# Two transformer layers with gated FFNs, spatial gating and compressed-key attention

A Trainium2 kernel in Tile, and a series of changes to it. Each change is traced through the code, then its result is given.

The kernel runs FFN, spatial gating and attention stages over 512 tokens of width 1024, with most fp32 matmul operands split into a high and a low float32r part and three matmuls for most products. A `Stream` object loads weight units from `wall` by DMA into `raw` tiles, splits them into a ring of `whi`/`wlo` tiles and hands them out through `take` and `free`. The activations stand in `xhi` and `xlo`, the intermediate rows in 24 slots of tag `slab`, and the sums in PSUM banks of tags `A` to `D`. In `nsa`, `merge` interleaves the score steps of block i, the value steps of block i - `LAG` and query fillers in code order. Dependencies between tiles are tracked from that code order, and a tile takes its slot at its first write.

## The inputs

The reference program's inputs, by name, type and shape:

~~~text
x: float32 [1, 512, 1024]
rel_table: float32 [32, 16]
ln_g: float32 [2, 3, 1024]
ln_b: float32 [2, 3, 1024]
ffn_w1: float32 [2, 2, 1024, 2816]
ffn_w3: float32 [2, 2, 1024, 2816]
ffn_w2: float32 [2, 2, 2816, 1024]
sgu_w_in: float32 [1, 1024, 4096]
sgu_ln_g: float32 [1, 2048]
sgu_ln_b: float32 [1, 2048]
sgu_w_s: float32 [1, 8, 128, 128]
sgu_b_s: float32 [1, 8, 128]
sgu_w_out: float32 [1, 2048, 1024]
kv_w: float32 [1024, 1536]
cmp_pe: float32 [2, 32, 64]
cmp_w1: float32 [2, 2048, 256]
cmp_b1: float32 [2, 256]
cmp_w2: float32 [2, 256, 64]
nsa_w_qg: float32 [1, 1024, 1072]
nsa_w_o: float32 [1, 1024, 1024]
~~~

## The kernel

This version passes the check below. Parts that the changes do not touch are left out, as marked.

~~~python
import itertools
import math
from contextlib import ExitStack
import concourse.bass as bass
import concourse.tile as tile
from concourse import mybir
from concourse.masks import make_identity
from concourse._compat import with_exitstack
F32 = mybir.dt.float32
F32R = mybir.dt.float32r
AF = mybir.ActivationFunctionType
ALU = mybir.AluOpType
PSUM = bass.MemoryType.PSUM
DRAM = bass.MemoryType.DRAM
P = 128
S = 512
D = 1024
NT = S // P
KD = D // P
FFN = 2816
NF = FFN // P
SGU_HALF = 2048
NSG = SGU_HALF // P
HEADS = 16
GROUPS = 4
HG = 4
DH = 64
NCMP = 31
PHI = 256
ALPHA = (2.0 * 2) ** 0.25
EPS = 1e-5
EPS_RES = EPS / (ALPHA * ALPHA)
NEG = -1e30
NREV = 640
NB = 5
NRAW = 3
NSUM = 4
NSLAB = 24
NPLAIN = 2
TAIL = 4
NLOC = 2
WARM = 10
LAG = 4
ORDER = ((0, 1, 3, 2), (0, 1, 3, 2), (0, 1, 3, 2), (0, 1, 2, 3))
FILL0 = (3, 3, 3, 3, 2, 2, 0, 0)
FILL = (2, 2, 2, 2, 2, 2, 2, 2)
TAGS = ("AA", "AA", "BB", "CD")
TURN = "BBD"
NK = 1
NU = 4
# ... lines 51 to 68 left out
):
    nc = tc.nc
    pool = lambda name, bufs, **kw: ctx.enter_context(tc.tile_pool(name=name, bufs=bufs, **kw))
    const = pool("const", 1)
    stream = pool("stream", NB)
    slabs = pool("slabs", 1)
    small = pool("small", 6)
    psum = pool("psum", 4, space=PSUM)
    dram = pool("dram", 1, space=DRAM)
    def bank(tag, name):
        return psum.tile([P, 512], F32, tag=tag, name=name, bufs={"A": 4, "B": 2, "C": 1, "D": 1}[tag])
    ident = const.tile([P, P], F32, name="ident")
    make_identity(nc, ident)
    half_neg = const.tile([P, 1], F32, name="half_neg")
    nc.vector.memset(half_neg, -0.5)
    x_sb = const.tile([P, NT, D], F32, name="x_sb")
    xhi = const.tile([P, 4, 4, 256], F32R, name="xhi")
    xlo = const.tile([P, 4, 4, 256], F32R, name="xlo")
    def slab(name):
        return slabs.tile([P, S], F32, tag="slab", name=name, bufs=NSLAB)
    def feat_rows(x, k, c0=0, c1=S):
        kb = k // 4
        if c1 - c0 == S:
            return x[:, kb::2, k % 4, :]
        j = c0 // 256
        return x[:, kb + 2 * j, k % 4, c0 - 256 * j:c1 - 256 * j]
    def split(hi, lo, src, sub=nc.vector):
        nc.scalar.activation(hi, src, AF.Copy)
        sub.tensor_tensor(lo, src, hi.bitcast(F32), op=ALU.subtract)
    class Stream:
        def __init__(self):
            self.unit = 0
            self.loads, self.jobs = [], []
            self.loaded, self.room, self.flip = 0, {0: NRAW, 1: NRAW, 2: NSUM}, 0
            self.cut = self.taken = self.freed = self.ring = 0
            self.raws, self.units, self.local, self.sums = {}, {}, {}, {}
            self.sums_pool, self.spare = None, []
        def loads_of(self, n, local=False, back=0):
            first = len(self.loads)
            at = self.unit - back
            for u in range(at, at + n):
                self.loads.append((u, 2 if local else self.flip))
                self.flip ^= not local
            self.unit = max(self.unit, at + n)
            return list(range(first, first + n))
        def plan(self, n):
            self.jobs += [("unit", i) for i in self.loads_of(n)]
        def plan_double(self):
            a, _, b, _ = self.loads_of(4)
            self.jobs += [("first", a), ("first", b), ("sum24", a), ("sum24", b), ("sum31", a), ("sum31", b),
                          ("last", a, b)]
        def plan_chunk(self):
            p11, p12 = self.loads_of(2), self.loads_of(2)
            p21, p22 = zip(*(self.loads_of(2, local=True) for _ in range(2)))
            again = [self.loads_of(1, back=3)[0], self.loads_of(1, back=1)[0]]
            each = lambda kind, of: [(kind, i) for i in of]
            self.jobs += each("keep", p11) + each("keep", p12)
            self.jobs += [("s2", *of) for of in zip(p11, p12, p21, p22)]
            self.jobs += each("unit", p22) + each("unit", p21) + each("unit", p12) + each("unit", again)
        def load(self, n=None):
            while self.loaded < (n or len(self.loads)):
                i = self.loaded
                u, kind = self.loads[i]
                if not self.room[kind] or (kind == 2 and self.sums_pool is None):
                    return
                self.room[kind] -= 1
                if kind == 2:
                    raw = self.sums_pool.tile([P, 1024], F32, tag="sum", name=f"raw{i}", bufs=NSUM)
                else:
                    raw = stream.tile([P, 1024], F32, tag=f"raw{kind}", name=f"raw{i}", bufs=NRAW)
                self.raws[i] = raw
                self.loaded += 1
                if i >= 4:
                    nc.sync.dma_start(raw, wall[u])
        def retire(self, i):
            del self.raws[i]
            self.room[self.loads[i][1]] += 1
        def mark(self, first, n, pool):
            for i in range(first, first + n):
                assert i >= self.cut
                self.local[i] = pool, n
        def prepare(self, i, hi, lo):
            kind, *of = self.jobs[i]
            u = of[0]
            if kind == "unit":
                if i < 4:
                    for k in range(2):
                        sl = slice(k * 512, k * 512 + 512)
                        split(hi[:, sl], lo[:, sl], self.raws[u][:, sl])
                        split_x(2 * i + k)
                else:
                    split(hi, lo, self.raws[u])
                self.retire(u)
                return
            half = lambda t, h: t[:, h * 512:(h + 1) * 512]
            if kind in ("first", "keep"):
                split(hi, lo, self.raws[u])
            elif kind == "s2":
                r11, r12, r21, r22 = (self.raws[j] for j in of)
                for o, a, b in ((r22, r21, r22), (r21, r11, r21), (r11, r11, r22), (r12, r12, r11)):
                    nc.vector.tensor_tensor(o, a, b, op=ALU.add)
                split(hi, lo, r11)
                self.retire(u)
            elif kind == "sum24":
                a11, a12, a22, a21 = (half(self.raws[u + n], h) for n in range(2) for h in range(2))
                s31, s24 = self.spare.pop() if self.spare else self.new_sums()
                nc.vector.tensor_tensor(half(s31, 1), a22, a21, op=ALU.add)
                nc.vector.tensor_tensor(half(s24, 0), a11, half(s31, 1), op=ALU.add)
                nc.vector.tensor_tensor(half(s24, 1), a12, half(s24, 0), op=ALU.add)
                nc.vector.tensor_tensor(half(s31, 0), a11, a21, op=ALU.add)
                self.sums[u] = s31
                self.retire(u)
# ... lines 181 to 187 left out
        def new_sums(self):
            return [self.sums_pool.tile([P, 1024], F32, tag="sum", name=f"sum{n}", bufs=NSUM) for n in (31, 24)]
        def pump(self, n=NB):
            while self.cut < len(self.jobs) and (self.cut in self.local or self.ring < n):
# ... lines 192 to 198 left out
                hi = src.tile([P, 1024], F32R, tag="whi", name=f"whi{i}", bufs=bufs)
                lo = src.tile([P, 1024], F32R, tag="wlo", name=f"wlo{i}", bufs=bufs)
# ... lines 201 to 203 left out
                self.load()
        def take(self):
            i = self.taken
            self.taken += 1
            return self.units.pop(i)
        def free(self, n=1):
            for _ in range(n):
                if self.freed not in self.local:
                    self.ring -= 1
                self.freed += 1
            self.pump()
    ws = Stream()
    def three(ps, pairs, first, last):
        n = len(pairs)
        for i, ((ah, al), (bh, bl)) in enumerate(pairs):
            nc.tensor.matmul(ps, ah, bh, start=first and i == 0, stop=False)
            nc.tensor.matmul(ps, ah, bl, start=False, stop=False)
            nc.tensor.matmul(ps, al, bh, start=False, stop=last and i == n - 1)
    def feat(ps, w, c0=0, c1=S):
        hi = w[0].rearrange("p (k m) -> p k m", k=KD)
        lo = w[1].rearrange("p (k m) -> p k m", k=KD)
        out = ps[:, c0:c1]
        if c1 - c0 == S:
            out = out.rearrange("p (j n) -> p j n", j=2)
        three(out, [((hi[:, k, :], lo[:, k, :]), (feat_rows(xhi, k, c0, c1), feat_rows(xlo, k, c0, c1)))
                    for k in range(KD)], True, True)
    def halves(name):
        units = [ws.take() for _ in range(4)]
        pss = [bank("A", name) for _ in range(4)]
        for c0 in (0, 256):
            for w, ps in zip(units, pss):
                feat(ps, w, c0, c0 + 256)
                if c0:
                    ws.free()
        return pss
    def tokmajor(ps, units, t):
        c0, c1 = t * P, (t + 1) * P
        for u, (hi, lo) in enumerate(units):
            h2 = hi.rearrange("p (k m) -> p k m", k=2)
            l2 = lo.rearrange("p (k m) -> p k m", k=2)
            three(ps, [((feat_rows(xhi, 2 * u + k, c0, c1), feat_rows(xlo, 2 * u + k, c0, c1)),
                        (h2[:, k, :], l2[:, k, :])) for k in range(2)], u == 0, u == 3)
    def rstd_of(var, eps):
        ve = small.tile([P, 1], F32, tag="ve", name="ve")
        nc.vector.tensor_scalar(ve, var, eps, None, op0=ALU.add)
        rs = small.tile([P, 1], F32, tag="rs", name="rs")
        nc.gpsimd.tensor_tensor(rs, ve, half_neg, op=ALU.pow)
        return rs
    def load_ln(src):
        gb = []
        for i in range(4):
            t = slab(f"gb{i}")
            nc.sync.dma_start(t, bass.AP(tensor=src.tensor, offset=src.offset + i * 512, ap=[[0, P], [1, 512]]))
            gb.append(t)
        return gb
    kept = {}
    def ln_tile(t, acc, c, gb, last, keep):
        st = small.tile([P, 2, 6], F32, tag="st", name="st")
# ... lines 262 to 266 left out
        mv = small.tile([P, 2], F32, tag="mv", name="mv")
# ... lines 268 to 280 left out
        for h in range(2):
# ... lines 282 to 288 left out
            if keep:
                x = slab(f"xf{t}{h}")
                nc.scalar.activation(x, pt, AF.Copy)
                kept[b, t % 2] = x.rearrange("p (k m) -> p k m", k=4)
    def down(n, rows, c, src, own=None, last=False, keep=False):
        acc = [[bank(TAGS[t][h], f"acc{t}{h}") for h in range(2)] for t in range(NT)]
        def step(t, j, a, w, halves=(0, 1)):
            s, e = j == 0, j == n - 1
            ahi, alo = a(t)
            for i, (st, mv) in enumerate(((ahi, w[0]), (ahi, w[1]), (alo, w[0]))):
                for h in halves:
                    nc.tensor.matmul(acc[t][h], st, mv[:, h * 512:(h + 1) * 512], start=s and i == 0,
                                     stop=e and i == 2)
        if own is not None:
            ws.mark(ws.taken + n - NLOC, NLOC, own)
        nxt = rows(0)
        for j in range(n - TAIL):
            a, w = nxt, ws.take()
            nxt = rows(j + 1)
            for t in range(NT):
                step(t, j, a, w)
            ws.free()
        gb = load_ln(src)
        tail = []
        for j in range(n - TAIL, n):
            tail.append((j, nxt, ws.take()))
            if j + 1 < n:
                nxt = rows(j + 1)
        for t in range(NT):
            for h in range(2):
                for j, a, w in tail:
                    step(t, j, a, w, (h,))
            if t == NT - 1:
                ws.free(TAIL)
            ln_tile(t, acc[t], c, gb, last, keep)
    def early_row(tile):
        hi, lo = (slab("s0").bitcast(F32R) for _ in range(2))
        split(hi, lo, tile)
        return hi, lo
    def split_rows(pool, tiles, first):
        def rows(j):
            if j == 0:
                hi, lo = first
            else:
                hi = pool.tile([P, S], F32R, tag="shi", name="shi", bufs=TAIL + 2)
                lo = pool.tile([P, S], F32R, tag="slo", name="slo", bufs=TAIL + 2)
                split(hi, lo, tiles[j])
            return lambda t: (hi[:, t * P:(t + 1) * P], lo[:, t * P:(t + 1) * P])
        return rows
    def plan_ffn():
        ws.plan(2 * NPLAIN)
        for _ in range((NF - NPLAIN) // 2):
            ws.plan_double()
        ws.plan(NF)
    def plan_sgu():
        ws.plan(4)
        ws.plan_chunk()
        ws.plan_chunk()
        ws.plan(2)
        ws.plan_double()
        ws.plan_double()
        ws.plan(2 + NSG)
    def combos(x, fp, own=False, later=False):
        new = lambda n: [fp.tile([P, 4, 256], F32R, tag=f"x{n}{h}", name=f"x{n}{h}", bufs=1) for h in ("hi", "lo")]
        t2, t1, t3 = new("t2"), new("t1"), new("t3")
        own4 = new("t4") if own else None
        t4, then = [], []
        for e in range(2):
            cs = slice(e * P, e * P + P)
            b11, b21, b12, b22 = (x(b, e) for b in range(4))
            s1, s2, s3, s4 = (slab(f"t{n}").rearrange("p (k m) -> p k m", k=4) for n in range(4))
            def begin():
                nc.vector.tensor_tensor(s1, b11, b12, op=ALU.subtract)
                nc.vector.scalar_tensor_tensor(s2, s1, -1.0, b22, op0=ALU.mult, op1=ALU.subtract)
                split(t2[0][:, :, cs], t2[1][:, :, cs], s2)
            def second(cs=cs, s1=s1):
                split(t1[0][:, :, cs], t1[1][:, :, cs], s1)
            def rest(cs=cs, b12=b12, b21=b21, b22=b22, s2=s2, s3=s3, s4=s4):
                nc.vector.tensor_tensor(s3, b22, b12, op=ALU.subtract)
                split(t3[0][:, :, cs], t3[1][:, :, cs], s3)
                nc.vector.scalar_tensor_tensor(s4, s2, -1.0, b21, op0=ALU.mult, op1=ALU.subtract)
                if own:
                    split(own4[0][:, :, cs], own4[1][:, :, cs], s4)
            begin()
            if later:
                then += [second, rest]
            else:
                second()
                rest()
            if not own:
                t4.append(lambda s4=s4, cs=cs: split(xhi[:, 2, :, cs], xlo[:, 2, :, cs], s4))
        return (t1, t2, t3, own4 or t4) + ((then,) if later else ())
    def double(x, out):
        first = [ws.take() for _ in range(2)]
        s24 = [ws.take() for _ in range(2)]
        half = lambda u, h: [a[:, h * 512:(h + 1) * 512].rearrange("p (k m) -> p k m", k=4) for a in u]
        pp = [bank("A", f"p{s}")[:, :256] for s in range(2)]
        qq = [bank("B", f"q{s}")[:, :256] for s in range(2)]
        rr = [bank("CD"[s], f"r{s}")[:, :256] for s in range(2)]
        rows1, rows2, second_half, first_half = zip(*(out(s) for s in range(2)))
        tmp = [(r[:, :256], r[:, 256:], c) for r, c in zip(rows1, rows2)]
        def product(ps, w, b, start):
            for k in range(4):
                for i, (st, mv) in enumerate(((0, 0), (0, 1), (1, 0))):
                    nc.tensor.matmul(ps, w[st][:, k, :], b[mv][:, k, :], start=start and k == 0 and i == 0,
                                     stop=k == 3 and i == 2, skip_group_check=True)
        for s in range(2):
            product(pp[s], half(first[s], 0), x["b11"], True)
# ... lines 397 to 418 left out
        for s in range(2):
            product(pp[s], half(last, s), x["t4"], False)
            first_half[s](pp[s])
        ws.free()
    def blocks_of(t1, t2, t3):
        blk = lambda b: (xhi[:, b], xlo[:, b])
        return dict(b11=blk(0), b21=blk(1), b22=blk(3), t1=t1, t2=t2, t3=t3, t4=blk(2))
    def ffn(idx, last=False, first=False, keep=False):
        hts = []
        def gate(f, pa, pb):
            h = slab(f"h{f}")
            nc.scalar.activation(h, pa, AF.Silu)
            nc.vector.tensor_tensor(h, h, pb, op=ALU.mult)
            hts.append(h)
        with tc.tile_pool(name=f"up{idx}", bufs=2, reuse_waits="tile") as fp:
            ws.sums_pool = fp
            ws.spare.append(ws.new_sums())
            if not first:
                pss = halves("pab")
                x32 = lambda b, e: kept.pop((b, e))
                t1, t2, t3, t4, then = combos(x32, fp, later=True)
                for f in then[::2]:
                    f()
                gate(0, pss[0], pss[1])
                gate(1, pss[2], pss[3])
                for f in then[1::2]:
                    f()
            else:
                x32 = lambda b, e: xf[:, 4 * (b % 2):4 * (b % 2) + 4, 256 * (b // 2) + e * P:256 * (b // 2) + e * P + P]
                pss = [bank(tag, "pab") for tag in "AACD"]
                for k in range(KD):
                    if k % 2 == 0:
                        w = [a.rearrange("p (k f m) -> p k f m", k=2, f=4) for a in ws.take()]
                    for f in range(4):
                        out = pss[f].rearrange("p (j n) -> p j n", j=2)
                        xk = feat_rows(xhi, k), feat_rows(xlo, k)
                        for i, (st, mv) in enumerate(((0, 0), (0, 1), (1, 0))):
                            nc.tensor.matmul(out, w[st][:, k % 2, f, :], xk[mv], start=k == 0 and i == 0,
                                             stop=k == KD - 1 and i == 2)
                    if k % 2:
                        ws.free()
                    if k == 1:
                        t1, t2, t3, t4, then = combos(x32, fp, later=True)
                    elif k == 5:
                        for f in then:
                            f()
                gate(0, pss[0], pss[1])
                gate(1, pss[2], pss[3])
            for f in t4:
                f()
            x = blocks_of(t1, t2, t3)
            def gated(_):
                tmp = fp.tile([P, 768], F32, tag="tmp", name="tmp", bufs=4)
                h = slab(f"h{len(hts)}")
                hts.append(h)
                def first_half(ps):
                    nc.scalar.activation(h[:, :256], ps, AF.Silu, scale=-1.0)
                    nc.vector.tensor_tensor(h, h, tmp[:, :512], op=ALU.mult)
                return (tmp[:, :512], tmp[:, 512:],
                        lambda: nc.scalar.activation(h[:, 256:], tmp[:, 512:], AF.Silu, scale=-1.0), first_half)
            while len(hts) < NF:
                double(x, gated)
                if first and len(hts) == 4:
                    for t in range(NT):
                        nc.sync.dma_start(x_sb[:, t, :], x_tok[t])
            ws.sums_pool = None
        with tc.tile_pool(name=f"dn{idx}", bufs=2, reuse_waits="tile") as fp:
            down(NF, split_rows(fp, hts, early_row(hts[0])), 0.5 / ALPHA, lnp[idx], fp, last, keep)
    def sgu(idx):
        us = [None] * NSG
        with tc.tile_pool(name="sgu", bufs=2, reuse_waits="tile") as sp:
# ... lines 490 to 494 left out
            wst = sp.tile([P, 8, P], F32, tag="wst", name="wst", bufs=1)
# ... lines 496 to 499 left out
            bst = sp.tile([P, 8, P], F32, tag="bst", name="bst", bufs=1)
            nc.sync.dma_start(bst, bass.AP(tensor=b_s.tensor, offset=b_s.offset, ap=[[0, P], [1, 8 * P]]))
            gb = sp.tile([P, 2, NSG], F32, tag="gb", name="gbf", bufs=1)
# ... lines 503 to 505 left out
            stats = sp.tile([P, NT, 4, 6], F32, tag="stats", name="stats", bufs=1)
            v = [[None] * NT for _ in range(4)]
            mvs = []
            def product(ps, b, start):
                w = [[a.rearrange("p (k c) -> p k c", k=2) for a in ws.take()] for _ in range(2)]
                for e in range(2):
                    for k in range(4):
                        cs = slice(e * P, e * P + P)
                        for i, (st, mv) in enumerate(((0, 0), (0, 1), (1, 0))):
                            nc.tensor.matmul(ps[e], b[st][:, k, cs], w[k // 2][mv][:, k % 2, :],
                                             start=start and k == 0 and i == 0, stop=k == 3 and i == 2,
                                             skip_group_check=True)
                ws.free(2)
            def new(c, t):
                v[c][t] = slab(f"v{c}{t}")
                return v[c][t]
            def done(c, t, src, scale=1.0):
                nc.scalar.activation(v[c][t], src, AF.Gelu, scale=scale)
                nc.vector.bn_stats(stats[:, t, c, :], v[c][t])
            def plus(c, t, ps):
                nc.vector.tensor_tensor(v[c][t], v[c][t], ps, op=ALU.add)
# ... lines 527 to 555 left out
            ones = small.tile([P, P], F32, tag="ones", name="ones", bufs=1)
# ... lines 557 to 563 left out
            for t in range(NT):
                mv = small.tile([P, 2], F32, tag="mvv", name="mvv", bufs=NT)
                nc.vector.bn_aggr(mv, stats[:, t, :, :])
                rs = rstd_of(mv[:, 1:2], EPS)
                nb = small.tile([P, 1], F32, tag="nb", name="nb", bufs=NT)
                nc.vector.scalar_tensor_tensor(nb, mv[:, 0:1], -1.0, rs, op0=ALU.mult, op1=ALU.mult)
                mvs.append((rs, nb))
            def normal(c):
                for t in range(NT):
                    nc.scalar.activation(v[c][t], v[c][t], AF.Identity, scale=mvs[t][0], bias=mvs[t][1])
            def mixed(j, m):
# ... lines 575 to 579 left out
                b = sp.tile([P, P], F32, tag="b", name="b")
# ... lines 581 to 586 left out
            def mix(j):
                m = mixed(j, sp.tile([P, S], F32, tag="m", name="m", bufs=1))
                nc.vector.tensor_tensor(us[j], us[j], m, op=ALU.mult)
            def plain(j):
                ps = bank("A", "pu")
                feat(ps, ws.take())
                ws.free()
                us[j] = slab(f"u{j}")
                nc.scalar.activation(us[j], ps, AF.Gelu)
            def pair(j):
                def out(s):
                    a, b = us[j + 2 * s], us[j + 2 * s + 1] = slab(f"u{j + 2 * s}"), slab(f"u{j + 2 * s + 1}")
                    def first_half(ps):
                        nc.scalar.activation(b[:, :256], ps, AF.Gelu, scale=-1.0)
                        nc.scalar.activation(a, a, AF.Gelu)
                    return a, b[:, 256:], lambda: nc.scalar.activation(b[:, 256:], b[:, 256:], AF.Gelu,
                                                                       scale=-1.0), first_half
                double(x, out)
# ... lines 605 to 624 left out
        with tc.tile_pool(name="dnsgu", bufs=2, reuse_waits="tile") as sp:
            down(NSG, split_rows(sp, us, first), 1.0 / ALPHA, lnp[idx], sp, keep=True)
    v_dr = dram.tile([P, NT, 1024], F32, name="v_dr")
    k_dr = dram.tile([2, 2, 2, P, S], F32, name="k_dr")
    rev_dr = dram.tile([HEADS, NREV], F32, name="rev_dr")
    skew_dr = [dram.tile([P, NREV], F32, name=f"skew_dr{h}") for h in range(HEADS)]
    kc, vc = [], []
    def rel_bias(kp):
        rl = small.tile([32, HEADS], F32, tag="rl", name="rl", bufs=1)
        nc.sync.dma_start(rl, rel)
        oh = kp.tile([P, D], F32, tag="cw", name="oh", bufs=4)
# ... lines 636 to 638 left out
        rv = kp.tile([P, D], F32, tag="cw", name="rv", bufs=4)
# ... lines 640 to 646 left out
    def shared_kv():
        kvc = pool("kvc", 1)
        kc.extend(kvc.tile([P, GROUPS, 32], F32R, name=f"kc{i}") for i in range(2))
        vc.append(kvc.tile([P, GROUPS, 2, DH], F32R, name="vc"))
        with tc.tile_pool(name="kv", bufs=2, reuse_waits="tile") as kp:
            pe = kp.tile([P, 2, 2, 16], F32, tag="pe", name="pe", bufs=1)
            nc.sync.dma_start(pe, cmp_pe)
            b1 = kp.tile([P, 2, 2], F32, tag="b1", name="b1", bufs=1)
            nc.sync.dma_start(b1, cmp_b1)
            w2 = kp.tile([P, 2, 2, P], F32, tag="w2", name="w2", bufs=1)
# ... lines 657 to 659 left out
            for t in range(NT):
                ps = bank("A", "pv")
                tokmajor(ps, us, t)
                vv = kp.tile([P, 8, 2, DH], F32R, tag="vv", name="vv")
# ... lines 664 to 668 left out
            for kv in range(2):
                fl = kp.tile([P, 16, GROUPS, NCMP], F32, tag="fl", name="fl")
# ... lines 671 to 685 left out
            for br in range(2):
                for gp in range(2):
# ... lines 688 to 690 left out
                    hi = kp.tile([P, 512], F32R, tag="hi", name="khi")
                    lo = kp.tile([P, 512], F32R, tag="lo", name="klo")
# ... lines 693 to 696 left out
            for kv in range(2):
                flat = fls[kv].rearrange("p j g n -> p j (g n)")
                pss = [bank("B", "ph"), bank("B", "ph")]
                for q in range(4):
                    cw = kp.tile([P, D], F32, tag="cw", name="cw", bufs=4)
# ... lines 702 to 708 left out
                for m in range(2):
                    hd = kp.tile([P, NC4], F32, tag="hd", name="hd", bufs=4)
# ... lines 711 to 726 left out
    def nsa(idx):
        with tc.tile_pool(name="nsa", bufs=2, reuse_waits="tile") as ap:
            qs = [None] * HEADS
            def queries(j, ps):
                for e in range(2):
                    r, o = slice(e * DH, e * DH + DH), slice(DH - e * DH, P - e * DH)
                    q = ap.tile([P, S], F32R, tag="qs", name=f"qs{2 * j + e}", bufs=8)
                    nc.scalar.activation(q[r, :], ps[r, :], AF.Copy, scale=DH ** -0.5)
                    nc.vector.scalar_tensor_tensor(q[o, :], ps[r, :], DH ** -0.5, q[r, :].bitcast(F32),
                                                   op0=ALU.mult, op1=ALU.subtract)
                    qs[2 * j + e] = q
# ... lines 738 to 748 left out
            gates = ap.tile([P, 3, HEADS, NT], F32, tag="gates", name="gates", bufs=1)
# ... lines 750 to 759 left out
            def load_group(g):
                gp, r0 = g // 2, (g % 2) * DH
                ks, vt, ub = [], [], []
                for hh in range(HG):
                    u = ap.tile([P, S], F32, tag=f"u{hh}", name=f"u{hh}", bufs=1) if hh < 2 else slab("u")
                    sk = skew_dr[g * HG + hh][:, :]
                    nc.sync.dma_start(u, bass.AP(tensor=sk.tensor, offset=sk.offset + P - 1,
                                                 ap=[[NREV - 1, P], [1, S]]))
                    ub.append(u)
                for br in range(2):
                    kk = []
                    for hl in range(2):
                        k = ap.tile([P, 32 * (1 - br) + S], F32R, tag=f"k{br}{hl}", name=f"k{br}{hl}", bufs=NK)
                        if br == 0:
                            nc.gpsimd.tensor_copy(k[:, :32], kc[hl][:, g, :].bitcast(F32))
                        for half in range(2):
                            nc.sync.dma_start(k[half * DH:half * DH + DH, 32 * (1 - br):].bitcast(F32),
                                              k_dr[br, gp, hl, r0:r0 + DH, :])
                        kk.append(k)
                    ks.append(kk)
                    v = ap.tile([P, NT, P], F32R, tag=f"v{br}", name=f"v{br}", bufs=1)
                    c0 = (br * GROUPS + g) * P
                    nc.sync.dma_start(v.bitcast(F32), v_dr[:, :, c0:c0 + P])
                    vt.append(v)
                env[g] = ks, vt, ub
            def stats():
                return (small.tile([P, HG], F32, tag="mn", name="mn"), small.tile([P, HG], F32, tag="sm", name="sm"))
            def inverse(sm):
                rc = small.tile([P, HG], F32, tag="rc", name="rc")
                nc.vector.reciprocal(rc, sm)
                return rc
            def score(g, qt, br, store):
                ks, vt, ub = env[g]
                qc = slice(qt * P, (qt + 1) * P)
                nk, ni = (qt + 1) * P, 8 * qt + 7
                j0 = 384 - P * qt + 31
                cmp = br == 1
                joint = cmp and 32 + nk <= S
                c0 = 32 if cmp else 0
                mn, sm = stats()
                per = S // nk
                pr, shared = [], []
                if cmp:
                    mnc, smc = stats()
                    pc = ap.tile([P, HG, 32], F32, tag="pc", name="pc", bufs=3)
                    if not joint:
                        psc = bank("A", "psc")
                def head(hh):
                    q = qs[g * HG + hh]
                    ps = bank("A", "pss")
                    for i in range(2):
                        k = ks[br - 1][i]
                        if joint:
                            nc.tensor.matmul(ps[:, :32 + nk], q[:, qc], k[:, :32 + nk], start=i == 0, stop=i == 1)
                        else:
                            nc.tensor.matmul(ps[:, :nk], q[:, qc], k[:, c0:c0 + nk], start=i == 0, stop=i == 1)
                            if cmp:
                                nc.tensor.matmul(psc[:, hh * 32:hh * 32 + 32], q[:, qc], k[:, :32],
                                                 start=i == 0, stop=i == 1)
                    if hh % per == 0:
                        shared.append(slab("p"))
                    p = shared[-1][:, hh % per * nk:(hh % per + 1) * nk]
                    m0 = 32 if joint else 0
                    nc.vector.tensor_tensor_reduce(
                        out=p[:, :nk], in0=ps[:, m0:m0 + nk], in1=ub[hh][:, S - nk:S], op0=ALU.add, op1=ALU.min,
                        scale=-1.0, scalar=3.0e38, accum_out=mn[:, hh:hh + 1])
                    nc.scalar.activation(p[:, :nk], p[:, :nk], AF.Exp, bias=mn[:, hh:hh + 1], scale=-1.0,
                                         accum_out=sm[:, hh:hh + 1])
                    pr.append(p)
                    if cmp:
                        src = ps[:, :ni] if joint else psc[:, hh * 32:hh * 32 + ni]
                        nc.vector.tensor_tensor_reduce(
                            out=pc[:, hh, :ni], in0=src, in1=ub[hh][:, j0:j0 + 16 * (ni - 1) + 1:16], op0=ALU.add,
                            op1=ALU.min, scale=-1.0, scalar=3.0e38, accum_out=mnc[:, hh:hh + 1])
                    if hh < HG - 1:
                        return
                    rc = inverse(sm)
                    for i in range(HG):
                        h = g * HG + i
                        nc.gpsimd.tensor_scalar(pr[i][:, :nk], pr[i][:, :nk], rc[:, i:i + 1],
                                                gates[:, br, h, qt:qt + 1], op0=ALU.mult, op1=ALU.mult)
                    if cmp:
                        nc.gpsimd.tensor_tensor(pc[:, :, :ni], pc[:, :, :ni],
                                                mnc.unsqueeze(2).to_broadcast([P, HG, ni]), op=ALU.subtract)
                        nc.scalar.activation(pc[:, :, :ni], pc[:, :, :ni], AF.Exp, scale=-1.0)
                        nc.vector.tensor_reduce(smc, pc[:, :, :ni], axis=mybir.AxisListType.X, op=ALU.add)
                        rc = inverse(smc)
                        sc = small.tile([P, HG], F32, tag="sc", name="sc")
                        nc.gpsimd.tensor_tensor(sc, rc, gates[:, 0, g * HG:(g + 1) * HG, qt], op=ALU.mult)
                        nc.gpsimd.tensor_tensor(pc[:, :, :ni], pc[:, :, :ni],
                                                sc.unsqueeze(2).to_broadcast([P, HG, ni]), op=ALU.mult)
                    store[g, qt, br] = pr, pc if cmp else None
                return [lambda hh=hh: head(hh) for hh in range(HG)]
            po_of = {}
            turns = itertools.cycle(TURN)
            outs = []
            def o_rows(x, g, qt):
                b, k, c = g // 2 + 2 * (qt // 2), 2 * (g % 2), (qt % 2) * P
                return x[:, b, k:k + 2, c:c + P]
            def flush(g, qt):
                po = po_of.pop((g, qt))
                qc = slice(qt * P, (qt + 1) * P)
                ol = slab("ol")[:DH, :]
                nc.scalar.activation(ol, po[DH:P, :], AF.Copy)
                o = ap.tile([P, 2, P], F32, tag="o", name="o", bufs=13)
                view = lambda a: a.rearrange("p (j e q) -> p j e q", j=2, e=2)
                for e in range(2):
                    nc.vector.tensor_tensor(o[e * DH:e * DH + DH], view(po[0:DH, :])[:, :, e, :],
                                            view(ol)[:, :, e, :], op=ALU.add)
                outs.append((g, qt, o))
                if g == GROUPS - 1:
                    for g_, qc_, o_ in outs:
                        split(o_rows(xhi, g_, qc_), o_rows(xlo, g_, qc_), o_, nc.gpsimd)
                    outs.clear()
            def value(g, qt, br, store):
                if br == 1:
                    po_of[g, qt] = bank("C", "po")
                po = po_of[g, qt]
                pr, pc = store.pop((g, qt, br))
                ni = 8 * qt + 7
                pts = {}
                def turn(kb):
                    n = ni if kb < 0 else P
                    pt = bank(next(turns), "pt")
                    for hh in range(HG):
                        src = pc[:, hh, :n] if kb < 0 else pr[hh][:, kb * P:(kb + 1) * P]
                        nc.tensor.transpose(pt[:n, hh * P:(hh + 1) * P], src, ident)
                    th = ap.tile([P, S], F32R, tag="th", name="th")
                    tl = ap.tile([P, S], F32R, tag="tl", name="tl")
                    split(th[:n, :], tl[:n, :], pt[:n, :])
                    pts[kb] = th[:n, :], tl[:n, :]
                def add(kb):
                    first, last = br == 1 and kb < 0, br == 2 and kb == qt
                    th, tl = pts.pop(kb)
                    v = vc[0][:ni, g].rearrange("p h d -> p (h d)") if kb < 0 else env[g][1][br - 1][:, kb, :]
                    nc.tensor.matmul(po, v, th, start=first, stop=False)
                    nc.tensor.matmul(po, v, tl, start=False, stop=last)
                    if last:
                        flush(g, qt)
                lo = -1 if br == 1 else 0
                steps = [lambda: turn(lo)]
                steps += [lambda kb=kb: (turn(kb), add(kb - 1)) for kb in range(lo + 1, qt + 1)]
                steps.append(lambda: add(qt))
                return steps
            def fill(j):
                hold = {}
                def step(k):
                    if k == 0:
                        hold["ps"], hold["w"] = bank("A", "pq"), ws.take()
                    hi, lo = (w.rearrange("p (k m) -> p k m", k=KD) for w in hold["w"])
                    three(hold["ps"].rearrange("p (j n) -> p j n", j=2),
                          [((hi[:, k, :], lo[:, k, :]), (feat_rows(xhi, k), feat_rows(xlo, k)))],
                          k == 0, k == KD - 1)
                    if k == KD - 1:
                        ws.free()
                        queries(j, hold["ps"])
                return [lambda k=k: step(k) for k in range(KD)]
            def merge(*lists):
                order = sorted(((i + 0.5) / len(l), li, i) for li, l in enumerate(lists) for i in range(len(l)))
                for _, li, i in order:
                    lists[li][i]()
            blocks = [(g, qt, br) for g in range(GROUPS) for qt in ORDER[g] for br in (1, 2)]
            store = {}
            filler = {}
            for g in range(GROUPS - 1):
                steps = fill(2 * g + 2) + fill(2 * g + 3)
                at = 0
                for i in range(8):
                    n = (FILL0 if g == 0 else FILL)[i]
                    filler[8 * g + i] = steps[at:at + n]
                    at += n
            load_group(0)
            for i in range(len(blocks) + LAG):
                lists = []
                if i < len(blocks):
                    lists.append(score(*blocks[i], store))
                if i >= LAG:
                    lists.append(value(*blocks[i - LAG], store))
                if filler.get(i):
                    lists.append(filler[i])
                merge(*lists)
                if i % 8 == 3 and i // 8 < GROUPS - 1:
                    load_group(i // 8 + 1)
            rows = lambda j: lambda t: tuple(feat_rows(x, j, t * P, (t + 1) * P) for x in (xhi, xlo))
            down(KD, rows, 1.0 / ALPHA, lnp[idx], keep=True)
    xf = x_sb.rearrange("p t (e c) -> p (t e) c", e=2)
    zero = slab("zero").bitcast(mybir.dt.bfloat16)[:, :S]
    nc.vector.memset(zero, 0.0)
    idle = bank("D", "idle")
    for _ in range(WARM):
        nc.tensor.matmul(idle, zero[:, :P], zero, start=True, stop=True)
    plan_ffn()
    plan_sgu()
    plan_ffn()
    ws.plan(12)
    plan_ffn()
    ws.plan(9 + KD)
    plan_ffn()
    assert ws.unit == wall.shape[0]
    ws.load(4)
    def split_x(k):
        hi, lo, src = feat_rows(xhi, k), feat_rows(xlo, k), xf[:, k, :].rearrange("p (j n) -> p j n", j=2)
        if k:
            split(hi, lo, src)
        else:
            nc.vector.tensor_copy(hi, src)
            nc.vector.tensor_tensor(lo, src, hi.bitcast(F32), op=ALU.subtract)
# ... lines 967 to 981 left out
def _buckets():
    import numpy as np
    n = np.arange(S - 1, -1, -1)
    nf = np.maximum(n, 1).astype(np.float32)
    large = 16 + (np.log(nf / np.float32(16)) / np.float32(math.log(128 / 16)) * np.float32(16)).astype(np.int32)
    b = np.where(n < 16, n, np.minimum(large, 31))
    oh = np.zeros((32, S), np.float32)
    oh[b, np.arange(S)] = 1.0
    return oh
def _layout(i):
    import numpy as np
    def cols(w):
        n = w.shape[1] // P
        return w.reshape(KD, P, n, P).transpose(2, 1, 0, 3).reshape(n, P, 1024)
    def chunks(w):
        n = w.shape[1] // 512
        return w.reshape(4, 2, P, n, 512).transpose(3, 0, 2, 1, 4).reshape(4 * n, P, 1024)
    def rows(w):
        return w.reshape(-1, P, 1024)
    def ffn(l, j):
        a, b = cols(i["ffn_w1"][l, j]), cols(i["ffn_w3"][l, j])
        swapped = a.reshape(NF, P, 2, 512)[:, :, ::-1].reshape(NF, P, 1024)
        up = np.concatenate([np.stack([a, b], 1)[:NPLAIN], np.stack([b, swapped], 1)[NPLAIN:]]).reshape(-1, P, 1024)
        if l == j == 0:
            f = up[:2 * NPLAIN].reshape(4, P, KD, P).transpose(2, 1, 0, 3)
            up[:4] = f.reshape(4, 2, P, 512).transpose(0, 2, 1, 3).reshape(4, P, 1024)
        return [up, rows(i["ffn_w2"][l, j])]
# ... lines 1009 to 1045 left out
def kernel(**inputs):
# ... lines 1047 to 1051 left out
    for name, a in _layout({k: np.asarray(v) for k, v in inputs.items()}).items():
        a = np.ascontiguousarray(a)
        arrays[f"in_{name}_dram"] = a
        args.append(nc.dram_tensor(f"in_{name}_dram", a.shape, mybir.dt.from_np(a.dtype), kind="ExternalInput").ap())
    args.append(nc.dram_tensor("out_0_dram", (NT, P, D), F32, kind="ExternalOutput").ap())
# ... lines 1057 to 1061 left out
~~~

## The check

Each version is built for the chip and then run in the instruction-level simulator with its race detector on. The run must end, and the outputs must be finite and agree with the reference within bounds. A version can fail by a data race (a PSUM bank conflict among them), a semaphore race, a deadlock, NaN or inf, wrong values, a read of memory that it has not written, or a refusal by the build. The simulator fills memory that was never written with NaN and refuses most reads of bytes that still belong to an earlier tile. Tile gives a tile its slot at its first write; tiles of one tag take their slots in the order in which the code first writes them, while other ready work may be reordered; a deadlock over slots is found when the kernel is built.

## Change 1, to the kernel above

~~~diff
--- before.py
+++ after.py
@@ -361,9 +361,8 @@
                 nc.vector.tensor_tensor(s1, b11, b12, op=ALU.subtract)
                 nc.vector.scalar_tensor_tensor(s2, s1, -1.0, b22, op0=ALU.mult, op1=ALU.subtract)
                 split(t2[0][:, :, cs], t2[1][:, :, cs], s2)
-            def second(cs=cs, s1=s1):
+            def rest(cs=cs, b12=b12, b21=b21, b22=b22, s1=s1, s2=s2, s3=s3, s4=s4):
                 split(t1[0][:, :, cs], t1[1][:, :, cs], s1)
-            def rest(cs=cs, b12=b12, b21=b21, b22=b22, s2=s2, s3=s3, s4=s4):
                 nc.vector.tensor_tensor(s3, b22, b12, op=ALU.subtract)
                 split(t3[0][:, :, cs], t3[1][:, :, cs], s3)
                 nc.vector.scalar_tensor_tensor(s4, s2, -1.0, b21, op0=ALU.mult, op1=ALU.subtract)
@@ -371,9 +370,8 @@
                     split(own4[0][:, :, cs], own4[1][:, :, cs], s4)
             begin()
             if later:
-                then += [second, rest]
+                then.append(rest)
             else:
-                second()
                 rest()
             if not own:
                 t4.append(lambda s4=s4, cs=cs: split(xhi[:, 2, :, cs], xlo[:, 2, :, cs], s4))
@@ -436,34 +434,20 @@
             if not first:
                 pss = halves("pab")
                 x32 = lambda b, e: kept.pop((b, e))
-                t1, t2, t3, t4, then = combos(x32, fp, later=True)
-                for f in then[::2]:
-                    f()
+                t1, t2, t3, t4 = combos(x32, fp)
                 gate(0, pss[0], pss[1])
                 gate(1, pss[2], pss[3])
-                for f in then[1::2]:
-                    f()
             else:
+                for f in range(2):
+                    ps2 = []
+                    for _ in range(2):
+                        ps = bank("A", "pab")
+                        feat(ps, ws.take())
+                        ws.free()
+                        ps2.append(ps)
+                    gate(f, *ps2)
                 x32 = lambda b, e: xf[:, 4 * (b % 2):4 * (b % 2) + 4, 256 * (b // 2) + e * P:256 * (b // 2) + e * P + P]
-                pss = [bank(tag, "pab") for tag in "AACD"]
-                for k in range(KD):
-                    if k % 2 == 0:
-                        w = [a.rearrange("p (k f m) -> p k f m", k=2, f=4) for a in ws.take()]
-                    for f in range(4):
-                        out = pss[f].rearrange("p (j n) -> p j n", j=2)
-                        xk = feat_rows(xhi, k), feat_rows(xlo, k)
-                        for i, (st, mv) in enumerate(((0, 0), (0, 1), (1, 0))):
-                            nc.tensor.matmul(out, w[st][:, k % 2, f, :], xk[mv], start=k == 0 and i == 0,
-                                             stop=k == KD - 1 and i == 2)
-                    if k % 2:
-                        ws.free()
-                    if k == 1:
-                        t1, t2, t3, t4, then = combos(x32, fp, later=True)
-                    elif k == 5:
-                        for f in then:
-                            f()
-                gate(0, pss[0], pss[1])
-                gate(1, pss[2], pss[3])
+                t1, t2, t3, t4 = combos(x32, fp)
             for f in t4:
                 f()
             x = blocks_of(t1, t2, t3)
~~~

The change merges `second` into `rest`, calls `combos` without `later` in both branches of `ffn`, and replaces the first branch's shared k loop over four banks with one `feat` call per unit. Two things are to be checked: whether the first four units of `wall`, as `_layout` packs them, have the order that `feat` reads, and whether all of `xhi` and `xlo` is split before the first `feat` reads it.

For `l == j == 0`, `_layout` transposes the first four units with `(2, 1, 0, 3)` to the order k, p, f, m and puts two k into each unit. The eight 128-column blocks of unit u are therefore k = 2u for f = 0 to 3, then k = 2u + 1 for f = 0 to 3. The deleted loop read them that way, with `k=2, f=4`. `feat` reads a unit with `"p (k m) -> p k m", k=KD`, as eight k blocks of a single f. Block 1 of unit 0 is k = 0, f = 1, and is multiplied with feature rows 1. Of the 32 blocks, only block 0 of unit 0 and block 7 of unit 3 meet their own rows and bank.

For the second place, `prepare` calls `split_x(2 * i + k)` for units 0 to 3, once per block of `xhi` and `xlo`, and `pump` has room for all four with `NB = 5`. This place does not decide. The two `gate` calls build 256 hidden features from misplaced weights, and `down` carries them into the output.

Verdict: it gives wrong values.

Result: the version gave wrong values.

~~~text
output 0 (1, 512, 1024): relative error 6.101e-02 (under 2e-2 is asked for); farthest at (0, 225, 936): -0.9005711078643799 for -0.5228484869003296
~~~

## Change 2, to the kernel above

~~~diff
--- before.py
+++ after.py
@@ -361,9 +361,8 @@
                 nc.vector.tensor_tensor(s1, b11, b12, op=ALU.subtract)
                 nc.vector.scalar_tensor_tensor(s2, s1, -1.0, b22, op0=ALU.mult, op1=ALU.subtract)
                 split(t2[0][:, :, cs], t2[1][:, :, cs], s2)
-            def second(cs=cs, s1=s1):
+            def rest(cs=cs, b12=b12, b21=b21, b22=b22, s1=s1, s2=s2, s3=s3, s4=s4):
                 split(t1[0][:, :, cs], t1[1][:, :, cs], s1)
-            def rest(cs=cs, b12=b12, b21=b21, b22=b22, s2=s2, s3=s3, s4=s4):
                 nc.vector.tensor_tensor(s3, b22, b12, op=ALU.subtract)
                 split(t3[0][:, :, cs], t3[1][:, :, cs], s3)
                 nc.vector.scalar_tensor_tensor(s4, s2, -1.0, b21, op0=ALU.mult, op1=ALU.subtract)
@@ -371,9 +370,8 @@
                     split(own4[0][:, :, cs], own4[1][:, :, cs], s4)
             begin()
             if later:
-                then += [second, rest]
+                then.append(rest)
             else:
-                second()
                 rest()
             if not own:
                 t4.append(lambda s4=s4, cs=cs: split(xhi[:, 2, :, cs], xlo[:, 2, :, cs], s4))
@@ -436,13 +434,9 @@
             if not first:
                 pss = halves("pab")
                 x32 = lambda b, e: kept.pop((b, e))
-                t1, t2, t3, t4, then = combos(x32, fp, later=True)
-                for f in then[::2]:
-                    f()
+                t1, t2, t3, t4 = combos(x32, fp)
                 gate(0, pss[0], pss[1])
                 gate(1, pss[2], pss[3])
-                for f in then[1::2]:
-                    f()
             else:
                 x32 = lambda b, e: xf[:, 4 * (b % 2):4 * (b % 2) + 4, 256 * (b // 2) + e * P:256 * (b // 2) + e * P + P]
                 pss = [bank(tag, "pab") for tag in "AACD"]
~~~

The change merges `second` into `rest` inside `combos` and, in the branch of `ffn` that is not first, runs all of `combos` before the two `gate` calls. Two things are to be checked: whether each `rest` kept in `then` works on the `s1` to `s4` of its own pass, and whether the `slab` tiles of `combos` can get slots ahead of those that `gate` writes.

`rest` takes `cs`, the blocks and `s1` to `s4` as default arguments, and Python evaluates those when the `def` runs, once per value of `e`. In the first branch, `then` holds two such functions until `k == 5`; each still works on the slabs and the column slice of its own pass. `begin` has no defaults, but it is called inside its own pass. Without `later`, `combos` returns four items, which matches `t1, t2, t3, t4 = combos(x32, fp)`.

In the other branch the kept inputs are `x = slab(f"xf{t}{h}")`, four times two, so 8 slabs. `combos` writes 2 times 4 = 8 more, the two `gate` calls write 2, and `load_ln` accounts for 4: 22 against `NSLAB = 24`. The readers of the kept tiles and of `s1` to `s3` all stand inside `combos`, in front of the gates; only the two `s4` slabs stay until the `t4` loop. `combos` takes no PSUM bank, so the four `A` banks of `halves` wait unharmed for the gates. No slot is awaited from a later instruction.

Verdict: it passes the check.

Result: the version passed the check.

## Change 3, on top of change 2

~~~diff
--- before.py
+++ after.py
@@ -138,7 +138,7 @@
                     raw = stream.tile([P, 1024], F32, tag=f"raw{kind}", name=f"raw{i}", bufs=NRAW)
                 self.raws[i] = raw
                 self.loaded += 1
-                if i >= 4:
+                if i >= 2:
                     nc.sync.dma_start(raw, wall[u])
         def retire(self, i):
             del self.raws[i]
@@ -151,13 +151,8 @@
             kind, *of = self.jobs[i]
             u = of[0]
             if kind == "unit":
-                if i < 4:
-                    for k in range(2):
-                        sl = slice(k * 512, k * 512 + 512)
-                        split(hi[:, sl], lo[:, sl], self.raws[u][:, sl])
-                        split_x(2 * i + k)
-                else:
-                    split(hi, lo, self.raws[u])
+                for sl in (slice(0, 512), slice(512, 1024)) if i < 2 else (slice(0, 1024),):
+                    split(hi[:, sl], lo[:, sl], self.raws[u][:, sl])
                 self.retire(u)
                 return
             half = lambda t, h: t[:, h * 512:(h + 1) * 512]
~~~

The change lets `load` issue the DMA for every load from index 2 on, and makes `prepare` split the first two units by halves and later ones whole, without calling `split_x`. Two things are to be checked: whether every block of `xhi` and `xlo` is written before the first matmul reads it, and whether `raws[2]` and `raws[3]` hold their `wall` units when `split` reads them.

`split_x(k)` writes block k of the features through `feat_rows(xhi, k)` and `feat_rows(xlo, k)`. In the version it starts from, `prepare` calls it as `split_x(2 * i + k)` for i = 0 to 3 and k = 0 to 1, which names each of the `KD` = 8 blocks exactly once. The diff deletes this call and its replacement loop splits only `self.raws[u]` into `hi` and `lo`. In the first `ffn`, the loop `for k in range(KD):` starts at k = 0 with matmuls whose moving operands are `feat_rows(xhi, 0)` and `feat_rows(xlo, 0)`. The `t4` splits come after that loop and fill only `xhi[:, 2]` and `xlo[:, 2]`. The first matmul therefore reads bytes of `xhi` that hold no value, NaN in the simulator.

For the second place, `ws.load(4)` now issues `nc.sync.dma_start(raw, wall[u])` for i = 2 and 3, with u = 2 and 3, directly after making each tile. The later `split` reads the tile and is ordered behind the DMA, so these raws hold their units. The failure lies in the features, which nothing has written when the first matmul reads `xhi`.

Verdict: it reads memory that it has not written, or goes out of bounds.

Result: the version read memory that it had not written, or went out of bounds.

~~~text
RuntimeError: Attempt to read data for sbuf tensor xhi_80 (id: 9) accessed memory that's uninitialized
~~~

## Change 4, to the kernel above

~~~diff
--- before.py
+++ after.py
@@ -81,6 +81,7 @@
     make_identity(nc, ident)
     half_neg = const.tile([P, 1], F32, name="half_neg")
     nc.vector.memset(half_neg, -0.5)
+    const.tile([P, 8], F32, name="pad")
     x_sb = const.tile([P, NT, D], F32, name="x_sb")
     xhi = const.tile([P, 4, 4, 256], F32R, name="xhi")
     xlo = const.tile([P, 4, 4, 256], F32R, name="xlo")
@@ -850,6 +851,7 @@
                                                 sc.unsqueeze(2).to_broadcast([P, HG, ni]), op=ALU.mult)
                     store[g, qt, br] = pr, pc if cmp else None
                 return [lambda hh=hh: head(hh) for hh in range(HG)]
+            deferred = []
             po_of = {}
             turns = itertools.cycle(TURN)
             outs = []
@@ -863,14 +865,16 @@
                 nc.scalar.activation(ol, po[DH:P, :], AF.Copy)
                 o = ap.tile([P, 2, P], F32, tag="o", name="o", bufs=13)
                 view = lambda a: a.rearrange("p (j e q) -> p j e q", j=2, e=2)
-                for e in range(2):
-                    nc.vector.tensor_tensor(o[e * DH:e * DH + DH], view(po[0:DH, :])[:, :, e, :],
-                                            view(ol)[:, :, e, :], op=ALU.add)
-                outs.append((g, qt, o))
-                if g == GROUPS - 1:
-                    for g_, qc_, o_ in outs:
-                        split(o_rows(xhi, g_, qc_), o_rows(xlo, g_, qc_), o_, nc.gpsimd)
-                    outs.clear()
+                def total():
+                    for e in range(2):
+                        nc.vector.tensor_tensor(o[e * DH:e * DH + DH], view(po[0:DH, :])[:, :, e, :],
+                                                view(ol)[:, :, e, :], op=ALU.add)
+                    outs.append((g, qt, o))
+                    if g == GROUPS - 1:
+                        for g_, qc_, o_ in outs:
+                            split(o_rows(xhi, g_, qc_), o_rows(xlo, g_, qc_), o_, nc.gpsimd)
+                        outs.clear()
+                deferred.append(total)
             def value(g, qt, br, store):
                 if br == 1:
                     po_of[g, qt] = bank("C", "po")
@@ -917,7 +921,11 @@
             def merge(*lists):
                 order = sorted(((i + 0.5) / len(l), li, i) for li, l in enumerate(lists) for i in range(len(l)))
                 for _, li, i in order:
+                    due = deferred[:]
+                    deferred.clear()
                     lists[li][i]()
+                    for f in due:
+                        f()
             blocks = [(g, qt, br) for g in range(GROUPS) for qt in ORDER[g] for br in (1, 2)]
             store = {}
             filler = {}
@@ -940,6 +948,8 @@
                 merge(*lists)
                 if i % 8 == 3 and i // 8 < GROUPS - 1:
                     load_group(i // 8 + 1)
+            for f in deferred:
+                f()
             rows = lambda j: lambda t: tuple(feat_rows(x, j, t * P, (t + 1) * P) for x in (xhi, xlo))
             down(KD, rows, 1.0 / ALPHA, lnp[idx], keep=True)
     xf = x_sb.rearrange("p t (e c) -> p (t e) c", e=2)
~~~

The change adds an unused `pad` tile and moves the sums and splits of `flush` into `total`, which `merge` runs after its next step and a final loop drains. Two things are to be checked: whether each `total` reads `po` ahead of the first write of the next `po` in bank `C`, and whether all splits into `xhi` and `xlo` are issued before `down` reads them.

`flush` runs in the last step of a block with `br == 2` and appends `total`. `merge` copies `deferred` before a step and runs the copies after it, so a `total` runs after the very next step, in the same merge or the following one. The next `po` comes from `bank("C", "po")` while the lists are built, but it takes the single slot of tag `C` at its first write. That write is `add(-1)` in the second value step, behind the step `turn(-1)`. The first step after the flush is thus never that write, and both additions that read the old `po` are issued ahead of it.

Four groups with four query tiles give 16 flushes. The last one is the final step of the final merge, so its `total` is left in `deferred`; `for f in deferred:` runs it in front of `down`. The first `total` of group 3 finds 13 entries in `outs`, which `bufs=13` covers. Fillers read `xhi` up to i = 23, and group 3 is first flushed at i = 25 + `LAG` = 29. `pad` is neither written nor read.

Verdict: it passes the check.

Result: the version passed the check.

## Change 5, on top of change 2

~~~diff
--- before.py
+++ after.py
@@ -827,23 +827,33 @@
                             op1=ALU.min, scale=-1.0, scalar=3.0e38, accum_out=mnc[:, hh:hh + 1])
                     if hh < HG - 1:
                         return
+                    if cmp:
+                        nc.gpsimd.tensor_tensor(pc[:, :, :ni], pc[:, :, :ni],
+                                                mnc.unsqueeze(2).to_broadcast([P, HG, ni]), op=ALU.subtract)
+                    defer(normal)
+                    store[g, qt, br] = pr, pc if cmp else None
+                def normal():
                     rc = inverse(sm)
                     for i in range(HG):
                         h = g * HG + i
                         nc.gpsimd.tensor_scalar(pr[i][:, :nk], pr[i][:, :nk], rc[:, i:i + 1],
                                                 gates[:, br, h, qt:qt + 1], op0=ALU.mult, op1=ALU.mult)
                     if cmp:
-                        nc.gpsimd.tensor_tensor(pc[:, :, :ni], pc[:, :, :ni],
-                                                mnc.unsqueeze(2).to_broadcast([P, HG, ni]), op=ALU.subtract)
                         nc.scalar.activation(pc[:, :, :ni], pc[:, :, :ni], AF.Exp, scale=-1.0)
-                        nc.vector.tensor_reduce(smc, pc[:, :, :ni], axis=mybir.AxisListType.X, op=ALU.add)
-                        rc = inverse(smc)
-                        sc = small.tile([P, HG], F32, tag="sc", name="sc")
-                        nc.gpsimd.tensor_tensor(sc, rc, gates[:, 0, g * HG:(g + 1) * HG, qt], op=ALU.mult)
-                        nc.gpsimd.tensor_tensor(pc[:, :, :ni], pc[:, :, :ni],
-                                                sc.unsqueeze(2).to_broadcast([P, HG, ni]), op=ALU.mult)
-                    store[g, qt, br] = pr, pc if cmp else None
+                        defer(normal_cmp)
+                def normal_cmp():
+                    nc.vector.tensor_reduce(smc, pc[:, :, :ni], axis=mybir.AxisListType.X, op=ALU.add)
+                    rc = inverse(smc)
+                    sc = small.tile([P, HG], F32, tag="sc", name="sc")
+                    nc.gpsimd.tensor_tensor(sc, rc, gates[:, 0, g * HG:(g + 1) * HG, qt], op=ALU.mult)
+                    nc.gpsimd.tensor_tensor(pc[:, :, :ni], pc[:, :, :ni],
+                                            sc.unsqueeze(2).to_broadcast([P, HG, ni]), op=ALU.mult)
                 return [lambda hh=hh: head(hh) for hh in range(HG)]
+            deferred, due = [], []
+            defer = deferred.append
+            def settle():
+                while due:
+                    due.pop(0)()
             po_of = {}
             turns = itertools.cycle(TURN)
             outs = []
@@ -857,14 +867,16 @@
                 nc.scalar.activation(ol, po[DH:P, :], AF.Copy)
                 o = ap.tile([P, 2, P], F32, tag="o", name="o", bufs=13)
                 view = lambda a: a.rearrange("p (j e q) -> p j e q", j=2, e=2)
-                for e in range(2):
-                    nc.vector.tensor_tensor(o[e * DH:e * DH + DH], view(po[0:DH, :])[:, :, e, :],
-                                            view(ol)[:, :, e, :], op=ALU.add)
-                outs.append((g, qt, o))
-                if g == GROUPS - 1:
-                    for g_, qc_, o_ in outs:
-                        split(o_rows(xhi, g_, qc_), o_rows(xlo, g_, qc_), o_, nc.gpsimd)
-                    outs.clear()
+                def total():
+                    for e in range(2):
+                        nc.vector.tensor_tensor(o[e * DH:e * DH + DH], view(po[0:DH, :])[:, :, e, :],
+                                                view(ol)[:, :, e, :], op=ALU.add)
+                    outs.append((g, qt, o))
+                    if g == GROUPS - 1:
+                        for g_, qc_, o_ in outs:
+                            split(o_rows(xhi, g_, qc_), o_rows(xlo, g_, qc_), o_, nc.gpsimd)
+                        outs.clear()
+                defer(total)
             def value(g, qt, br, store):
                 if br == 1:
                     po_of[g, qt] = bank("C", "po")
@@ -880,7 +892,9 @@
                         nc.tensor.transpose(pt[:n, hh * P:(hh + 1) * P], src, ident)
                     th = ap.tile([P, S], F32R, tag="th", name="th")
                     tl = ap.tile([P, S], F32R, tag="tl", name="tl")
-                    split(th[:n, :], tl[:n, :], pt[:n, :])
+                    nc.scalar.activation(th[:n, :], pt[:n, :], AF.Copy)
+                    defer(lambda: nc.vector.tensor_tensor(tl[:n, :], pt[:n, :], th[:n, :].bitcast(F32),
+                                                          op=ALU.subtract))
                     pts[kb] = th[:n, :], tl[:n, :]
                 def add(kb):
                     first, last = br == 1 and kb < 0, br == 2 and kb == qt
@@ -892,8 +906,8 @@
                         flush(g, qt)
                 lo = -1 if br == 1 else 0
                 steps = [lambda: turn(lo)]
-                steps += [lambda kb=kb: (turn(kb), add(kb - 1)) for kb in range(lo + 1, qt + 1)]
-                steps.append(lambda: add(qt))
+                steps += [lambda kb=kb: (turn(kb), settle(), add(kb - 1)) for kb in range(lo + 1, qt + 1)]
+                steps.append(lambda: (settle(), add(qt)))
                 return steps
             def fill(j):
                 hold = {}
@@ -911,7 +925,10 @@
             def merge(*lists):
                 order = sorted(((i + 0.5) / len(l), li, i) for li, l in enumerate(lists) for i in range(len(l)))
                 for _, li, i in order:
+                    due.extend(deferred)
+                    deferred.clear()
                     lists[li][i]()
+                    settle()
             blocks = [(g, qt, br) for g in range(GROUPS) for qt in ORDER[g] for br in (1, 2)]
             store = {}
             filler = {}
@@ -934,6 +951,8 @@
                 merge(*lists)
                 if i % 8 == 3 and i // 8 < GROUPS - 1:
                     load_group(i // 8 + 1)
+            while deferred:
+                deferred.pop(0)()
             rows = lambda j: lambda t: tuple(feat_rows(x, j, t * P, (t + 1) * P) for x in (xhi, xlo))
             down(KD, rows, 1.0 / ALPHA, lnp[idx], keep=True)
     xf = x_sb.rearrange("p t (e c) -> p (t e) c", e=2)
~~~

The change defers the score normalisation, the `tl` subtraction and the sums of `flush` through `deferred` and `due`, which `merge` and the value steps drain with `settle`. Two things are to be checked: whether each `tl` is written before the matmul in `add` that reads it, and whether `normal` and `normal_cmp` have finished with `pr` and `pc` before `turn` transposes them.

`turn(kb)` writes `th` and defers the subtraction that writes `tl`. The next step of `merge` starts with `due.extend(deferred)`, on the same list that `settle` empties. If that step belongs to the score or the filler, the `settle()` behind it issues the subtraction. If it is the next value step, `(turn(kb), settle(), add(kb - 1))` issues it before the matmuls, and the last step begins with `settle()`. Each `tl` is written ahead of its reader. Only kb and kb + 1 overlap, which two `th` slots and the three banks of `TURN = "BBD"` cover.

Head 3 of block i defers `normal`, which runs with the next step and defers `normal_cmp` for the one after that. The value steps of block i start in merge i + 4, and three merges of more than two steps each lie between, so `pr` and `pc` are finished before `turn` transposes them. A `total` is settled before `add(-1)` first writes the next `po`, since `turn(-1)` and a `settle()` come in front of it. `while deferred:` drains the rest ahead of `down`.

Verdict: it passes the check.

Result: the version passed the check.

## Change 6, on top of change 4

~~~diff
--- before.py
+++ after.py
@@ -798,8 +798,7 @@
                 joint = cmp and 32 + nk <= S
                 c0 = 32 if cmp else 0
                 mn, sm = stats()
-                per = S // nk
-                pr, shared = [], []
+                pr = []
                 if cmp:
                     mnc, smc = stats()
                     pc = ap.tile([P, HG, 32], F32, tag="pc", name="pc", bufs=3)
@@ -817,9 +816,7 @@
                             if cmp:
                                 nc.tensor.matmul(psc[:, hh * 32:hh * 32 + 32], q[:, qc], k[:, :32],
                                                  start=i == 0, stop=i == 1)
-                    if hh % per == 0:
-                        shared.append(slab("p"))
-                    p = shared[-1][:, hh % per * nk:(hh % per + 1) * nk]
+                    p = slab("p")
                     m0 = 32 if joint else 0
                     nc.vector.tensor_tensor_reduce(
                         out=p[:, :nk], in0=ps[:, m0:m0 + nk], in1=ub[hh][:, S - nk:S], op0=ALU.add, op1=ALU.min,
~~~

The change gives every head in `score` its own `p` slab, where heads with a short `nk` used to share one. Two things are to be checked: whether the `NSLAB` slots of tag `slab` cover all `p`, `u` and `ol` tiles live at once across `LAG` blocks, and whether every column of `p` that `turn` transposes lies within the `nk` columns written.

Each block now writes four `p` slabs. Block i - 4 gives up its slabs after `turn(qt)`; the latest such step is the fifth of six for qt = 3, `br == 1`, at 4.5/6 = 0.75 in the order of `merge`. Heads 0 to 2 of block i stand at 0.125, 0.375 and 0.625, head 3 at 0.875. At head 2 the live `p` tiles are 4 + 12 + 3 = 19, and at head 3 they are 16. Only `hh` 2 and 3 put `u` in a slab; `load_group` runs after i = 8g + 3 while group g is read up to i = 8g + 7, which makes 4. One `ol` lives from its flush to its `total`. The sum is 24, which is `NSLAB`, so no first write waits for a later reader.

`nk` is `(qt + 1) * P`. The reduction, the `Exp` and the scaling by `rc` and `gates` all cover `[:, :nk]`. `turn` reads `kb * P` to `(kb + 1) * P` with kb at most qt, so its last column is `nk` - 1. The unwritten rest of a slab is never read.

Verdict: it passes the check.

Result: the version passed the check.

## Change 7, on top of change 5

~~~diff
--- before.py
+++ after.py
@@ -925,10 +925,11 @@
             def merge(*lists):
                 order = sorted(((i + 0.5) / len(l), li, i) for li, l in enumerate(lists) for i in range(len(l)))
                 for _, li, i in order:
-                    due.extend(deferred)
+                    due = deferred[:]
                     deferred.clear()
                     lists[li][i]()
-                    settle()
+                    for f in due:
+                        f()
             blocks = [(g, qt, br) for g in range(GROUPS) for qt in ORDER[g] for br in (1, 2)]
             store = {}
             filler = {}
~~~

The change makes `merge` copy `deferred` into a local `due` and run those entries after the step, in place of extending the outer `due` and calling `settle`. Two things are to be checked: whether each `tl` is written before the matmul in `add` that reads it, and whether each `total` reads `po` before the next `po` in bank `C` is first written.

The assignment `due = deferred[:]` makes `due` local to `merge`. The outer `due` then stays empty, and `settle()` inside the value steps does nothing. Block 4 is group 0, qt = 3, `br == 1`, and its six value steps run in merge 8 at (j + 0.5)/6. Step 2 stands at 0.417 and step 3 at 0.583. The nearest score heads stand at 0.375 and 0.625, and the two filler steps of `FILL[0]` at 0.25 and 0.75, so nothing lies between. Step 2 runs `turn(1)` and defers the subtraction for its `tl`. Step 3 finds it in the local `due`, runs `turn(2)`, an empty `settle()` and `add(1)`, and only then the subtraction. The matmul on `tl` is issued before that tile is written; both slots of the tag have been used by earlier `tl` tiles, so it reads their bytes.

For the second place, a `total` runs after the first step behind its flush, and `add(-1)` stands in the second value step of the next block, so bank `C` is read in time. The stale `tl` breaks the version.

Verdict: it reads memory that it has not written, or goes out of bounds.

Result: the version read memory that it had not written, or went out of bounds.

~~~text
RuntimeError: Attempt to read data for sbuf tensor tl_14794 (id: 1903) accessed memory that's potentially conflicting with
  - tl_14700 (line 894, id: 1883)
  - tl_14751 (line 894, id: 1897)
~~~
